# A change to a kernel

A Trainium2 kernel in Tile. Each change is traced through the code before it is run; then its result is given, and at the end why.

## The inputs

From the reference program:

~~~python
D_MODEL = 1024
BATCH = 1
SEQ = 1024
DEPTH = 1
MEM_LEN = 256
EPS = 1e-6
HEAD_DIM = 64
ATTN_WIDTH = D_MODEL // 2
ATTN_Q_HEADS = ATTN_WIDTH // HEAD_DIM
ATTN_KV_HEADS = 2
ATTN_REP = ATTN_Q_HEADS // ATTN_KV_HEADS
KV_WIDTH = ATTN_KV_HEADS * HEAD_DIM
WINDOW = 128
ATTN_BLOCK = 128
SGU_WIDTH = D_MODEL - ATTN_WIDTH
SGU_GROUP_DIM = 64
SGU_GROUPS = SGU_WIDTH // SGU_GROUP_DIM
SGU_CHUNK = 128
IN_WIDTH = ATTN_WIDTH + 2 * KV_WIDTH + 2 * SGU_WIDTH
X_HEADS = 4
X_HEAD_DIM = D_MODEL // X_HEADS
N_GROUPS = 4
EXPERTS_PER_GROUP = 8
N_EXPERTS = N_GROUPS * EXPERTS_PER_GROUP
TOP_K = 2
D_EXPERT = D_MODEL // 2
MOE_BLOCK = 256
kernel_name = "hymba_swa_sgu_memxattn_hmoe"
_drawn_inputs = setup_inputs
def setup_inputs(seed: int = 0) -> dict:
    key = jax.random.key(seed)
    ks = jax.random.split(key, 32)
    f32 = jnp.float32
    nrm = lambda k, shape, s: jax.random.normal(k, shape, f32) * s
    gain = lambda k, n: 1.0 + 0.02 * jax.random.normal(k, (n,), f32)
    return {
        "x": nrm(ks[0], (BATCH, SEQ, D_MODEL), 1.0),
        "mem": nrm(ks[1], (BATCH, MEM_LEN, D_MODEL), 1.0),
        "norm_mix": gain(ks[2], D_MODEL),
        "w_in": nrm(ks[3], (D_MODEL, IN_WIDTH), D_MODEL ** -0.5),
        "q_norm": gain(ks[4], HEAD_DIM),
        "k_norm": gain(ks[5], HEAD_DIM),
        "attn_sinks": nrm(ks[6], (ATTN_Q_HEADS,), 0.5),
        "sgu_norm": gain(ks[7], SGU_WIDTH),
        "sgu_w": nrm(ks[8], (SGU_GROUPS, SGU_CHUNK, SGU_CHUNK), SGU_CHUNK ** -0.5),
        "sgu_b": 1.0 + nrm(ks[9], (SGU_GROUPS, SGU_CHUNK), 0.1),
        "out_norm_attn": gain(ks[10], ATTN_WIDTH),
        "out_norm_sgu": gain(ks[11], SGU_WIDTH),
        "w_out": nrm(ks[12], (D_MODEL, D_MODEL), D_MODEL ** -0.5),
        "norm_cross": gain(ks[13], D_MODEL),
        "norm_mem": gain(ks[14], D_MODEL),
        "w_cq": nrm(ks[15], (D_MODEL, D_MODEL), D_MODEL ** -0.5),
        "w_ck": nrm(ks[16], (D_MODEL, D_MODEL), D_MODEL ** -0.5),
        "w_cv": nrm(ks[17], (D_MODEL, D_MODEL), D_MODEL ** -0.5),
        "cq_norm": gain(ks[18], X_HEAD_DIM),
        "ck_norm": gain(ks[19], X_HEAD_DIM),
        "w_co": nrm(ks[20], (D_MODEL, D_MODEL), D_MODEL ** -0.5),
        "norm_ffn": gain(ks[21], D_MODEL),
        "w_router_group": nrm(ks[22], (D_MODEL, N_GROUPS), D_MODEL ** -0.5),
        "w_router_expert": nrm(ks[23], (N_GROUPS, D_MODEL, EXPERTS_PER_GROUP), D_MODEL ** -0.5),
        "w1": nrm(ks[24], (N_EXPERTS, D_MODEL, D_EXPERT), D_MODEL ** -0.5),
        "w3": nrm(ks[25], (N_EXPERTS, D_MODEL, D_EXPERT), D_MODEL ** -0.5),
        "w2": nrm(ks[26], (N_EXPERTS, D_EXPERT, D_MODEL), D_EXPERT ** -0.5),
    }
def setup_inputs(seed=0):
    import zlib
    import numpy as np
    out = dict(_drawn_inputs(seed))
    spreads = {}
    factors = {'q_norm': 3.453,
     'k_norm': 2.781,
     'attn_sinks': 6.555,
     'sgu_norm': 5.432,
     'out_norm_attn': 2.96,
     'out_norm_sgu': 3.096,
     'norm_cross': 7.906,
     'norm_mem': 7.865,
     'cq_norm': 8.0,
     'ck_norm': 8.0,
     'norm_ffn': 2.772}
    for name, (base, spread) in spreads.items():
        noise = np.random.default_rng([zlib.crc32(name.encode()), seed]).standard_normal(out[name].shape)
        drawn = base * np.exp(spread * noise) if base else spread * noise
        out[name] = __import__('jax').numpy.asarray(drawn.astype(out[name].dtype))
    for name, factor in factors.items():
        out[name] = (out[name] * factor).astype(out[name].dtype)
    return out
~~~

## The kernel

This version passes the check below. Parts that the changes do not touch are left out, as marked.

~~~python
from contextlib import ExitStack, nullcontext
from itertools import chain, islice
import concourse.bass as bass
import concourse.tile as tile
from concourse import mybir
F32 = mybir.dt.float32
R32 = mybir.dt.float32r
BF16 = mybir.dt.bfloat16
I32 = mybir.dt.int32
AF = mybir.ActivationFunctionType
ALU = mybir.AluOpType
AX = mybir.AxisListType
PSUM = bass.MemoryType.PSUM
DRAM = bass.MemoryType.DRAM
P = 128
D = 1024
T = 1024
KB = D // P
# ... lines 19 to 25 stand in the diff
C_W = 62
UNITS = {"ck": 0, "cv": 8, "kv": 16, "q": 18, "g": 22, "u": 26, "out": 30, "cq": 38, "co": 46}
class Pre:
    def __init__(self, tc, a, L, xd):
        self.tc, self.nc, self.a, self.L, self.xd = tc, tc.nc, a, L, xd
        nc = self.nc
        self.c = L["const"].tile([P, C_W], F32, name="cst")
        nc.scalar.dma_start(self.c, a["cst"])
        cp = L["const"]
        self.ident = cp.tile([P, P], F32, name="ident")
# ... lines 36 to 41 stand in the diff
        self.npow = self.z[:, 3:4]
        nc.vector.memset(self.z[:, 0:1], 1.0)
        nc.vector.memset(self.z[0:64, 1:2], 1.0)
        nc.vector.memset(self.z[64:128, 2:3], 1.0)
        nc.scalar.activation(self.z[:, 4:5], self.z[:, 3:4], AF.Gelu_apprx_tanh)
# ... lines 47 to 52 stand in the diff
        self.pending.append(fn)
    def flush(self):
        fns, self.pending = self.pending, []
        for fn in fns:
            fn()
    def load(self, i):
        if i not in self.loaded:
            w = self.L["ring"].tile([P, 1024], F32, name="raw", bufs=3)
            self.nc.sync.dma_start(w, self.a["wp"][:, i, :])
            self.loaded[i] = w
    def unit(self, i):
        nc = self.nc
        self.load(i)
        w = self.loaded.pop(i)
        hi = self.L["ring"].tile([P, 1024], R32, name="whi", bufs=4)
        lo = self.L["ring"].tile([P, 1024], R32, name="wlo", bufs=4)
        nc.scalar.copy(hi, w)
        nc.vector.tensor_sub(lo, w, hi.bitcast(F32))
        return hi, lo
    def split(self, hi, lo, src, gain=None):
        nc = self.nc
        if gain is None:
            nc.scalar.copy(hi, src)
            nc.vector.tensor_sub(lo, src, hi.bitcast(F32))
        else:
            nc.scalar.activation(hi, src, AF.Copy, scale=gain)
            nc.vector.scalar_tensor_tensor(lo, src, gain, hi.bitcast(F32), op0=ALU.mult, op1=ALU.subtract)
    def mm3(self, out, ah, al, bh, bl, start, stop):
        mm = self.nc.tensor.matmul
        mm(out, ah, bh, start=start, stop=False)
        mm(out, ah, bl, start=False, stop=False)
        mm(out, al, bh, start=False, stop=stop)
    def act_set(self, n=8):
        hi = [self.L["act"].tile([P, 512], R32, name="ah%d" % k) for k in range(n)]
        lo = [self.L["act"].tile([P, 512], R32, name="al%d" % k) for k in range(n)]
        return hi, lo
    def group(self, i, hi, lo, tiles, evac, n=512):
        r = 1024 // n
        un = [self.unit(i + u) for u in range(KB // r)]
        for t in tiles:
            ps = self.L["ps"].tile([P, 512], F32, name="mm", bufs=2)
            for k in range(KB):
                wh, wl = un[k // r]
                s = slice((k % r) * n, (k % r + 1) * n)
                self.mm3(ps[:, :n], hi[k][:, t * P:(t + 1) * P], lo[k][:, t * P:(t + 1) * P],
                         wh[:, s], wl[:, s], k == 0, k == KB - 1)
# ... lines 99 to 104 left out
    def block(self, i, hi, lo):
        ps = self.rows(self.unit(i), None, hi, lo, range(KB))
        self.flush()
        return ps
    def rows(self, w, ps, hi, lo, ks):
        if ps is None:
            ps = self.L["ps"].tile([P, 512], F32, name="mm", bufs=2)
        for k in ks:
            s = slice(k * P, (k + 1) * P)
            self.mm3(ps, w[0][:, s], w[1][:, s], hi[k], lo[k], k == 0, k == KB - 1)
        return ps
    def blocks(self, i, hi, lo, first, wait, evac, late=False):
        w, ps = [], []
        n = 4 if late else 2
        for u in range(n):
            w.append(self.unit(i + u))
            p = self.L["ps"].tile([P, 512], F32, name="mm" if u < 2 else "sc", bufs=2)
            if u == 1 and not late:
                wait()
            ps.append(self.rows(w[u], p, hi, lo, first))
# ... lines 125 to 129 left out
        for u in range(n):
            self.rows(w[u], ps[u], hi, lo, range(len(first), KB))
# ... lines 132 to 134 left out
        for c in range(n, KB):
            evac(c, self.block(i + c, hi, lo))
            yield
    def rms(self, out, ss, n, eps=None, keep=None):
        nc = self.nc
        if keep is None:
            keep = self.L["tmp"].tile(list(out.shape), F32, name="msq%d" % out.shape[1], bufs=2)
# ... lines 142 to 145 left out
        nc.gpsimd.tensor_tensor(out, keep, self.npow.to_broadcast(list(out.shape)), op=ALU.pow)
        return keep
    def colsum(self, src):
        pt = self.L["ps"].tile([P, 512], F32, name="tp", bufs=2)
# ... lines 150 to 152 left out
    def rowsq(self, out, src, n):
        nc, L = self.nc, self.L
        st = L["tmp"].tile([P, 4, 2], F32, name="rsq", bufs=2)
        for t in range(n):
            for i in range(2):
                m = L["tmp"].tile([P, 512], F32, name="xr", bufs=4)
# ... lines 159 to 166 left out
    def setup(self):
        nc, a, cp = self.nc, self.a, self.L["const"]
        t = cp.tile([P, 4], F32, name="gk")
# ... lines 170 to 173 left out
        self.nsink = cp.tile([P, 8], F32, name="nsink")
        nc.vector.tensor_scalar(self.nsink, self.col(C_SINK, 8), -1.0, None, op0=ALU.mult)
    def setup_mixer(self):
        nc, a, cp = self.nc, self.a, self.L["early"]
        self.ones = cp.tile([P, P], F32, name="ones")
        nc.vector.memset(self.ones, 1.0)
        self.mask = cp.tile([P, 256], F32, name="mask")
        nc.gpsimd.memset(self.mask, 0.0)
        nc.gpsimd.affine_select(out=self.mask, in_=self.mask, pattern=[[1, 256]], compare_op=ALU.is_gt,
                                fill=NEG, base=0, channel_multiplier=-1)
        nc.gpsimd.affine_select(out=self.mask, in_=self.mask, pattern=[[-1, 256]], compare_op=ALU.is_ge,
                                fill=NEG, base=P, channel_multiplier=1)
        self.sgn = cp.tile([P, 512], F32, name="sgn")
        nc.sync.dma_start(self.sgn, a["sgu_norm"].to_broadcast([P, 512]))
        self.kh = cp.tile([P, 2, 5 * P], R32, name="kh")
        self.kl = cp.tile([P, 2, 5 * P], R32, name="kl")
        nc.vector.memset(self.kh[:, :, :P].bitcast(F32), 0.0)
        nc.vector.memset(self.kl[:, :, :P].bitcast(F32), 0.0)
        self.vv = cp.tile([P, 5, 2, 2, 64], R32, name="vv")
    def mem_stats(self):
        nc, a, L = self.nc, self.a, self.L
        ss = L["const"].tile([P, 8], F32, name="mss")
# ... lines 196 to 201 left out
    def memory(self):
        nc, a, L = self.nc, self.a, self.L
        rs, ep = self.rsm, self.epm
        hi, lo = self.act_set()
        for k in range(KB):
            m = L["tmp"].tile([P, 512], F32, name="xr", bufs=4)
            nc.sync.dma_start(m[:, :256], a["memT"][:, k, :])
            self.split(hi[k][:, :256], lo[k][:, :256], m[:, :256], self.col(C_MEM + k))
        self.md = L["dram"].tile([P, 4, 4, 512], R32, name="md")
        kn, km = {}, {}
        def kev(h2):
            def f(t, ps):
                st = L["tmp"].tile([P, 4], F32, name="kst", bufs=2)
                sq = L["tmp"].tile([P, 512], F32, name="sq", bufs=4)
                for i in range(2):
                    s = slice(i * 256, (i + 1) * 256)
                    nc.scalar.activation(sq[:, s], ps[:, s], AF.Square, accum_out=st[:, i:i + 1])
                n = L["early"].tile([P, 512], F32, name="kn", bufs=2)
                nc.vector.tensor_copy(n, ps)
                self.rms(st[:, 2:4], st[:, 0:2], 256, ep[:, t:t + 1].to_broadcast([P, 2]))
                for i in range(2):
                    s = slice(i * 256, (i + 1) * 256)
                    nc.vector.tensor_scalar(n[:, s], n[:, s], st[:, 2 + i:3 + i], None, op0=ALU.mult)
                kn[t] = n
                if t == 1:
                    a, b = kn[0], kn[1]
                    for i in range(2):
                        s = slice(i * 256, (i + 1) * 256)
                        self.later(lambda i=i, s=s: turn(h2 + i, a[:, s], b[:, s]))
            return f
        def turn(h, n0, n1):
            pt = L["ps"].tile([P, 512], F32, name="tp", bufs=2)
# ... lines 234 to 237 left out
            k = L["mem"].tile([P, 2, 512], R32, name="km", bufs=2)
            for b in range(2):
                s = slice(b * 256, (b + 1) * 256)
                self.split(k[:, 0, s], k[:, 1, s], pt[:, s], self.ckgain[:, b:b + 1])
            nc.gpsimd.dma_start(self.md[:, h, 0:2], k)
        def vev(h2):
            def f(t, ps):
                v = L["mem"].tile([P, 2, 2, 256], R32, name="vm", bufs=1)
# ... lines 246 to 250 left out
        for h in (0, 2):
            yield from self.group(UNITS["ck"] + 2 * h, hi, lo, range(2), kev(h))
        for h in (0, 2):
            yield from self.group(UNITS["cv"] + 2 * h, hi, lo, range(2), vev(h))
    def start(self, hf, first=lambda: None):
        nc, a, L = self.nc, self.a, self.L
        self.hf = hf
        self.xh, self.xl = self.act_set()
        for k in range(KB):
            m = L["tmp"].tile([P, 512], F32, name="sq" if k % 2 else "xr", bufs=4)
# ... lines 261 to 263 left out
            self.split(self.xh[k], self.xl[k], m, self.col(C_MIX + k))
    def x_stats(self, hf):
        nc, a, L = self.nc, self.a, self.L
# ... lines 267 to 274 left out
    def kv(self):
        nc, L, hf = self.nc, self.L, self.hf
# ... lines 277 to 280 left out
        def ev(t, ps):
            s = slice((t + 1) * P, (t + 2) * P)
            st = L["tmp"].tile([P, 4], F32, name="kst4", bufs=2)
            sq = L["tmp"].tile([P, 512], F32, name="sq", bufs=4)
            for g in range(2):
                nc.scalar.activation(sq[:, g * 64:(g + 1) * 64], ps[:, g * 64:(g + 1) * 64], AF.Square,
                                     accum_out=st[:, g:g + 1])
            self.rms(st[:, 2:4], st[:, 0:2], 64, self.epx[:, t:t + 1].to_broadcast([P, 2]))
            n = L["early"].tile([P, 512], F32, name="kn", bufs=2)[:, :256]
            for g in range(2):
                nc.vector.tensor_scalar(n[:, g * P:(g + 1) * P].rearrange("p (r d) -> p r d", r=2),
                                        ps[:, None, g * 64:(g + 1) * 64].to_broadcast([P, 2, 64]),
# ... lines 293 to 297 left out
            pt = L["ps"].tile([P, 512], F32, name="tp", bufs=2)
# ... lines 299 to 301 left out
        yield from self.group(UNITS["kv"], self.xh, self.xl, range(4), ev, 256)
    def q(self):
        nc, L = self.nc, self.L
        def sums(j, sq):
            for t in range(4):
                nc.tensor.matmul(self.qps[:, t, 2 * j:2 * j + 2], sq[:, t * P:(t + 1) * P], self.z[:, 1:3],
                                 start=True, stop=True)
        self.qs = {}
        for j in range(4):
            ps = self.block(UNITS["q"] + j, self.xh, self.xl)
            for v in range(2):
                h = L["q2"].tile([P, 512], R32, name="q2", bufs=8)
                a, b = slice(v * 64, v * 64 + 64), slice(64 - v * 64, 128 - v * 64)
# ... lines 315 to 317 left out
            sq = L["tmp"].tile([P, 512], F32, name="sq", bufs=4)
            nc.scalar.activation(sq, ps, AF.Square)
            if j == 0:
                self.qps = L["ps"].tile([P, 4, 8], F32, name="rt", bufs=1)
            self.later(lambda j=j, sq=sq: sums(j, sq))
            yield
    def q_norm(self):
        nc, L = self.nc, self.L
        rq = L["half"].tile([P, 3, 4, 8], F32, name="rq", bufs=1)
        for t in range(4):
# ... lines 328 to 330 left out
            nc.gpsimd.tensor_tensor(rq[:, 1, t], rq[:, 0, t], self.npow.to_broadcast([P, 8]), op=ALU.pow)
            nc.vector.tensor_scalar(rq[:, 2, t], rq[:, 1, t], -1.0, None, op0=ALU.mult)
        self.rq, self.nrq = rq[:, 1], rq[:, 2]
    def gate(self):
        nc, L = self.nc, self.L
        self.g = L["mix"].tile([P, 4, 512], F32, name="t8b", bufs=1)
        self.gst = st = L["half"].tile([P, 16], F32, name="gst", bufs=1)
        def ev(t, ps):
            g = self.g[:, t]
            nc.scalar.activation(g, ps, AF.Gelu_apprx_tanh, scale=self.rs[:, t:t + 1])
            sq = L["tmp"].tile([P, 512], F32, name="sq", bufs=4)
            nc.scalar.activation(sq, g, AF.Square, accum_out=st[:, t:t + 1])
            self.rms(st[:, 4 + t:5 + t], st[:, t:t + 1], 512)
            nc.vector.scalar_tensor_tensor(g, g, st[:, 4 + t:5 + t], self.sgn, op0=ALU.mult, op1=ALU.mult)
        yield from self.group(UNITS["g"], self.xh, self.xl, range(4), ev)
    def mix_tokens(self):
        nc, L = self.nc, self.L
        for g in range(8):
            s = slice(g * 64, (g + 1) * 64)
            wh = L["early"].tile([P, P], R32, name="wsh", bufs=2)
            wl = L["early"].tile([P, P], R32, name="wsl", bufs=2)
            ws = L["early"].tile([P, P], F32, name="ws", bufs=2)
            nc.sync.dma_start(ws, self.a["sgu_wT"][:, g, :])
            nc.gpsimd.affine_select(out=ws, in_=ws, pattern=[[1, P]], compare_op=ALU.is_ge, fill=0.0, base=0,
                                    channel_multiplier=-1)
            self.split(wh, wl, ws)
            h = L["early"].tile([P, 4, 64], R32, name="vch", bufs=2)
            l = L["early"].tile([P, 4, 64], R32, name="vcl", bufs=2)
            self.split(h, l, self.g[:, :, s])
            ps = L["ps"].tile([P, 512], F32, name="sc", bufs=2)
            self.mm3(ps[:, :256], wh, wl, h.rearrange("p t d -> p (t d)"), l.rearrange("p t d -> p (t d)"), True, True)
# ... lines 362 to 365 left out
    def u(self):
        nc, L = self.nc, self.L
        st = self.gst
        def ev(t, ps):
# ... lines 370 to 373 left out
            sq = L["tmp"].tile([P, 512], F32, name="sq", bufs=4)
            nc.scalar.activation(sq, g, AF.Square, accum_out=st[:, 8 + t:9 + t])
            self.rms(st[:, 12 + t:13 + t], st[:, 8 + t:9 + t], 512)
            nc.scalar.activation(g, g, AF.Copy, scale=st[:, 12 + t:13 + t])
        yield from self.group(UNITS["u"], self.xh, self.xl, range(4), ev)
    def scores(self, t, v):
        nc, L = self.nc, self.L
        tt = self.hf * 4 + t
        qs = slice(t * P, (t + 1) * P)
        S = L["mix"].tile([P, 4, 256], F32, name="S", bufs=2)
        st = L["mix"].tile([P, 6, 4], F32, name="ast", bufs=3)
        kc = slice(0 if tt else P, 256)
        for jj in range(2):
            ps = L["ps"].tile([P, 2, 256], F32, name="sc", bufs=2)
            for i in range(2):
                j = 2 * jj + i
                win = slice(t * P, t * P + 256)
# ... lines 391 to 395 left out
        hs = slice(v * 4, v * 4 + 4)
# ... lines 397 to 407 left out
        nc.gpsimd.tensor_tensor(S[:, pn:, kc], S[:, pn:, kc],
                                st[:, 5, pn:, None].to_broadcast([P, 4 - pn, 256 - kc.start]), op=ALU.mult)
# ... lines 410 to 412 left out
    def values(self, t, v, S):
        nc, L = self.nc, self.L
        tt = self.hf * 4 + t
        rows = slice(v * 64, (v + 1) * 64)
        qs = slice(t * P, (t + 1) * P)
        blks = [0, 1] if tt > 0 else [1]
        parts = []
        for b in blks:
            pt = L["ps"].tile([P, 512], F32, name="tp", bufs=2)
            for j in range(4):
                nc.tensor.transpose(pt[:, j * P:(j + 1) * P], S[:, j, b * P:(b + 1) * P], self.ident)
            h = L["mix"].tile([P, 512], R32, name="pth", bufs=2)
            l = L["mix"].tile([P, 512], R32, name="ptl", bufs=2)
            self.split(h, l, pt)
            parts.append((b, h, l))
        def weigh():
            po = L["ps"].tile([P, 512], F32, name="av", bufs=1)
            for b, h, l in parts:
# ... lines 431 to 441 left out
        self.aT = self.L["mix"].tile([P, 4, 512], F32, name="t8a", bufs=1)
# ... lines 443 to 453 left out
    def norm(self, t):
        nc, L = self.nc, self.L
        aT = self.aT[:, :, t * P:(t + 1) * P]
        sq = L["tmp"].tile([P, 512], F32, name="sq", bufs=4)
        sj = sq.rearrange("p (j t) -> p j t", j=4)
        nc.scalar.activation(sj, aT, AF.Square)
        sm = L["tmp"].tile([P, P], F32, name="fr", bufs=1)
        nc.vector.reduce_sum(out=sm, in_=sq.rearrange("p (j t) -> p t j", j=4), axis=AX.X)
        ra = self.ra[:, t:t + 1]
        def factor():
            pt = L["ps"].tile([P, 512], F32, name="tp", bufs=2)
            nc.tensor.matmul(pt[:, 0:1], sm, self.z[:, 0:1], start=True, stop=True)
            self.rms(ra, pt[:, 0:1], 512)
            dg = L["tmp"].tile([P, P], F32, name="fr", bufs=1)
            nc.vector.tensor_scalar(dg, self.ident, ra, None, op0=ALU.mult)
            self.later(lambda: apply(dg))
        def apply(dg):
            pb = L["ps"].tile([P, 512], F32, name="tp", bufs=2)
            nc.tensor.matmul(pb[:, :P], self.ones, dg, start=True, stop=True)
            nc.vector.tensor_tensor(aT, aT, pb[:, None, :P].to_broadcast([P, 4, P]), op=ALU.mult)
        self.later(factor)
    def out_proj(self):
        nc, L, hf = self.nc, self.L, self.hf
        mh, ml = self.act_set()
        for b in range(4):
            pt = L["ps"].tile([P, 512], F32, name="tp", bufs=2)
# ... lines 480 to 482 left out
        x1 = [L["q2"].tile([P, 512], F32, name="q2", bufs=8) for k in range(KB)]
# ... lines 484 to 489 left out
        def ev(c, ps):
            xr = L["tmp"].tile([P, 512], F32, name="xr", bufs=4)
# ... lines 492 to 499 left out
    def sumsq(self, S, x, c):
# ... lines 501 to 503 left out
        else:
            sq = self.L["tmp"].tile([P, 512], F32, name="sq", bufs=4)
            nc.scalar.activation(sq, x, AF.Square)
            nc.vector.tensor_add(S, S, sq)
    def cross(self):
        nc, L = self.nc, self.L
# ... lines 510 to 521 left out
            ax = L["mix"].tile([P, 4, 512], F32, name="t8a", bufs=1)
        Q, V, A = {}, {}, {}
        def load_values(h):
            if h % 2:
                V[h] = L["mix"].tile([P, 4, 512], R32, name="t8b", bufs=1)[:, :2]
            else:
                V[h] = L["mem"].tile([P, 2, 512], R32, name="vm", bufs=1)
            nc.gpsimd.dma_start(V[h], self.md[:, h, 2:4])
        def proj(h, b):
            if b == 0:
                km = L["mem"].tile([P, 2, 512], R32, name="km", bufs=2)
# ... lines 533 to 536 left out
            for x in (qh, ql):
                x.append(L["q2"].tile([P, 512], R32, name="q2", bufs=8))
            self.split(qh[b], ql[b], ps)
            sq = L["tmp"].tile([P, 512], F32, name="sq", bufs=4)
            nc.scalar.activation(sq, ps, AF.Square)
            sqs.append(sq)
            if b:
                self.later(lambda: qnorm(st[:, 0, h], sqs))
        def scores(h, tp):
# ... lines 546 to 548 left out
                S = L["mix"].tile([P, 4, 256], F32, name="S", bufs=2)
                s2 = L["mix"].tile([P, 6, 4], F32, name="ast", bufs=3)
                A[h] = S, s2
            S, s2 = A[h]
            ps = L["ps"].tile([P, 2, 256], F32, name="sc", bufs=2)
            for i in range(2):
                t = 2 * tp + i
                s = slice(t * P, (t + 1) * P)
                for b in range(2):
                    w = slice(b * 256, (b + 1) * 256)
                    self.mm3(ps[:, i], qh[b][:, s], ql[b][:, s], km[:, 0, w], km[:, 1, w], b == 0, b == 1)
            self.flush()
            ts = slice(2 * tp, 2 * tp + 2)
# ... lines 562 to 571 left out
        def values(h):
            S = A.pop(h)[0]
            pth, ptl = [], []
            for m in range(2):
                pt = L["ps"].tile([P, 512], F32, name="tp", bufs=2)
                for t in range(4):
                    nc.tensor.transpose(pt[:, t * P:(t + 1) * P], S[:, t, m * P:(m + 1) * P], self.ident)
                pth.append(L["mix"].tile([P, 512], R32, name="pth", bufs=2))
                ptl.append(L["mix"].tile([P, 512], R32, name="ptl", bufs=2))
# ... lines 581 to 585 left out
        def weigh(h, pth, ptl):
            vm = V.pop(h)
            for b in range(2):
                po = L["ps"].tile([P, 512], F32, name="av", bufs=1)
                for m in range(2):
                    s = slice(m * 256 + b * P, m * 256 + (b + 1) * P)
                    self.mm3(po, vm[:, 0, s], vm[:, 1, s], pth[m], ptl[m], m == 0, m == 1)
                k = 2 * h + b
                if spill:
                    x = L["tmp"].tile([P, 512], F32, name="xr", bufs=4)
# ... lines 596 to 628 left out
    def co_parts(self):
        self.ah, self.al = self.act_set()
        for k in range(KB):
            ax = self.L["tmp"].tile([P, 512], F32, name="xr", bufs=4)
            self.nc.sync.dma_start(ax, self.axd[:, k])
            self.split(self.ah[k], self.al[k], ax)
    def co_proj(self, hf, wait=lambda: None):
        nc, L = self.nc, self.L
# ... lines 637 to 640 left out
        pr = L["ps"].tile([P, 512], F32, name="rt", bufs=1)
# ... lines 642 to 648 left out
        def store(c, x2):
            pt = L["ps"].tile([P, 512], F32, name="tp", bufs=2)
# ... lines 651 to 654 left out
            for dst in (self.xd, self.a["out"]):
                if hf:
                    xn = L["st"].tile([P, 4, P], F32, name="st", bufs=6)
                else:
                    xn = L["tmp"].tile([P, 4, P], F32, name="sq", bufs=4)
                if dst is self.xd:
                    nc.vector.tensor_mul(xn, ptv, fr[:, None, :].to_broadcast([P, 4, P]))
# ... lines 662 to 665 left out
        def ev(c, ps):
            x2 = L["tmp"].tile([P, 512], F32, name="xr", bufs=4)
            nc.sync.dma_start(x2, self.x1d[hf][:, c])
            nc.vector.tensor_add(x2, x2, ps)
            rh = L["pt"].tile([P, 512], R32, name="rh", bufs=1)
            rl = L["pt"].tile([P, 512], R32, name="rl", bufs=1)
            self.split(rh, rl, x2, self.col(C_FFN + c))
            self.sumsq(S2, x2, c)
            self.later(lambda: rest(c, x2, rh, rl))
        yield from self.blocks(UNITS["co"], h, l, range(4), wait, ev)
        self.s2, self.pr = S2, pr
    def co_tail(self, hf):
        nc, L, pr = self.nc, self.L, self.pr
        self.flush()
        with self.tc.high_priority(offset=60):
            lt = L["pt"].tile([P, 512], F32, name="rh", bufs=1)
            nc.vector.tensor_copy(lt[:100], pr[:100])
            pl = L["ps"].tile([P, 512], F32, name="tp", bufs=2)
            for t in range(4):
                nc.tensor.transpose(pl[:, t * P:t * P + 100], lt[:100, t * P:(t + 1) * P], self.ident[:100, :100])
            plv = pl.rearrange("p (t r) -> p t r", t=4)
            lg = self.logit[:, hf * 4:hf * 4 + 4, :]
            nc.scalar.copy(lg, plv[:, :, 64:100])
            nc.vector.tensor_add(lg, lg, plv[:, :, 0:36])
        self.rms(self.rs2[:, hf * 4:hf * 4 + 4], self.colsum(self.s2), D)
        self.last_rows()
        yield
    def router_weights(self):
        nc, L = self.nc, self.L
        self.fgain = L["half"].tile([P, D], F32, name="fgain")
        nc.sync.dma_start(self.fgain, self.a["norm_ffn"].to_broadcast([P, D]))
        raw = L["ring"].tile([P, 8, 36], F32, name="raw", bufs=3)
        nc.sync.dma_start(raw, self.a["wr"])
        self.wr = L["half"].tile([P, 8, 100], R32, name="wrp")
        nc.vector.memset(self.wr.bitcast(F32), 0.0)
        self.split(self.wr[:, :, 0:36], self.wr[:, :, 64:100], raw)
class Moe:
    BIG = 4096.0
    def __init__(self, tc, a, L, m, cap):
        self.tc, self.nc, self.a, self.L, self.m = tc, tc.nc, a, L, m
        self.cap = cap
    def consts(self):
        nc, cp = self.nc, self.L["const"]
        self.i32 = cp.tile([P, NE], F32, name="i32")
# ... lines 710 to 719 stand in the diff
        self.tok0 = cp.tile([P, 8], F32, name="tok0")
        nc.gpsimd.iota(self.tok0, pattern=[[P, 8]], base=-int(self.BIG), channel_multiplier=0,
                       allow_small_or_imprecise_dtypes=True)
        self.part0 = cp.tile([P, 1], F32, name="part0")
        nc.gpsimd.iota(self.part0, pattern=[[0, 1]], base=0, channel_multiplier=1,
                       allow_small_or_imprecise_dtypes=True)
        self.keep = cp.tile([P, 6, 8], F32, name="keep")
        self.M = cp.tile([P, 8, NE], BF16, name="M")
# ... lines 728 to 743 stand in the diff
                                fill=0.0, base=0, channel_multiplier=-1)
    def first(self, out, hot, x, mx, n):
        V = self.nc.vector
        for t in range(4):
            V.scalar_tensor_tensor(hot[:, t], x[:, t], mx[:, t:t + 1], self.i32[:, :n], op0=ALU.is_equal, op1=ALU.mult)
        V.tensor_reduce(out=out, in_=hot, axis=AX.X, op=ALU.min)
    def route(self, hf):
        nc, m = self.nc, self.m
        V, G, mm = nc.vector, nc.gpsimd, nc.tensor.matmul
        w = self.L["rt%d" % hf]
        ts = slice(4 * hf, 4 * hf + 4)
        def bc(ap, n):
            return ap[:, :, None].to_broadcast([P, 4, n])
        lgt, rs = m.logit[:, ts], m.rs2[:, ts]
        lg, le = lgt[:, :, 0:4], lgt[:, :, 4:36]
        it = self.i32[:, None, :].to_broadcast([P, 4, NE])
        i1, i2, p1, p2, g1, g2 = (self.keep[:, k, ts] for k in range(6))
        c = w.tile([P, 8, 4], F32, name="rcols")
        gx = w.tile([P, 4, 4], F32, name="gx")
        gh = w.tile([P, 4, 4], F32, name="gh")
        gm, gi, m1, m2, d, t1 = (c[:, k] for k in range(6))
        V.reduce_max(out=gm, in_=lg, axis=AX.X)
        self.first(gi, gh, lg, gm, 4)
        V.tensor_tensor(gh, it[:, :, :4], bc(gi, 4), op=ALU.not_equal)
        lh = w.tile([P, 2, 4, NE], F32, name="lh")
        lm, hot = lh[:, 0], lh[:, 1]
        E = w.tile([P, 2, 4, NE], BF16, name="E")
        V.scalar_tensor_tensor(lm.rearrange("p t (g e) -> p t g e", g=4),
                               gh[:, :, :, None].to_broadcast([P, 4, 4, 8]), NEG,
                               le.rearrange("p t (g e) -> p t g e", g=4), op0=ALU.mult, op1=ALU.add)
        V.reduce_max(out=m1, in_=lm, axis=AX.X)
        self.first(i1, hot, lm, m1, NE)
        V.tensor_tensor(E[:, 0], it, bc(i1, NE), op=ALU.is_equal)
        V.scalar_tensor_tensor(lm, E[:, 0], -3.0e38, lm, op0=ALU.mult, op1=ALU.add)
        V.reduce_max(out=m2, in_=lm, axis=AX.X)
        self.first(i2, hot, lm, m2, NE)
        self.chosen = V.tensor_tensor(E[:, 1], it, bc(i2, NE), op=ALU.is_equal)
        M = self.M
        G.tensor_tensor(M[:, ts], E[:, 0], E[:, 1], op=ALU.add)
        yield
        pp = self.L["ps"].tile([P, 4, NE], F32, name="tp", bufs=2)
        for t in range(4 * hf):
            mm(pp, self.ones_b, M[:, t:t + 1].to_broadcast([P, 4, NE]), start=t == 0, stop=False)
# ... lines 787 to 789 left out
        for t in range(3):
            mm(pp[:, t + 1:], self.ones_b, M[:, 4 * hf + t:4 * hf + t + 1].to_broadcast([P, 3 - t, NE]),
               start=False, stop=t == 2)
        vb = w.tile([P, 2, 2, 4, NE], BF16, name="vb")
        V.tensor_tensor(vb[:, 0], E, self.tok0[:, None, ts, None].to_broadcast([P, 2, 4, NE]), op=ALU.mult)
# ... lines 795 to 797 left out
        V.tensor_tensor(pe, E, pp[:, None].to_broadcast([P, 2, 4, NE]), op=ALU.mult)
        V.reduce_sum(out=places, in_=pe, axis=AX.X)
        yield
        pi = self.L["ps"].tile([P, NE], F32, name="tp", bufs=2)
        S = []
        for e in range(2):
            for t in range(4):
                s = w.tile([P, P], BF16, name="S", bufs=8)
                (G if e and t >= 2 else V).tensor_scalar(s, self.i128, places[:, e, t:t + 1], None,
# ... lines 807 to 811 left out
        if hf == 0:
            V.scalar_tensor_tensor(self.cap_idx, pi, self.BIG, self.spare, op0=ALU.add, op1=ALU.min)
# ... lines 814 to 834 left out
        pt = self.L["ps"].tile([P, 2, 3, NE], F32, name="tp", bufs=2)
        n = 0
        for e in range(2):
            vg = w.tile([P, 2, 3, 4, NE], BF16, name="vg")
            for k in range(3):
                for i, x in enumerate((rb[:, k, e], rb[:, k, 2])):
                    G.tensor_tensor(vg[:, i, k], E[:, e], bc(x, NE), op=ALU.mult)
            yield
            for t in range(4):
                mm(pt, S[4 * e + t], vg[:, :, :, t], start=n == 0, stop=n == 7)
                n += 1
        if hf == 0:
            V.reduce_sum(out=self.tb, in_=pt.rearrange("p i k e -> p i e k"), axis=AX.X)
        else:
            x = w.tile([P, 2, NE], F32, name="tbx")
            V.reduce_sum(out=x, in_=pt.rearrange("p i k e -> p i e k"), axis=AX.X)
            V.tensor_add(self.tb, self.tb, x)
    def stream(self, r, src):
        for i in range(3):
            r.append([])
            for u in range(4):
                k = self.turns % (self.nraw + self.nmore)
                self.turns += 1
                pool, n = ("raw", self.nraw) if k < self.nraw else ("more", self.nmore)
                w = self.L[pool].tile([P, 1024], F32, name="ew", bufs=n)
                self.nc.sync.dma_start(w, src(i, slice(u * 1024, (u + 1) * 1024)))
                r[i].append(w)
                yield
    def weights(self, src):
        r = []
        run_all(self.stream(r, src))
        return r
    def expert(self, e):
        return self.weights(lambda i, s: self.a["wm"][e, :, i, s])
    def ahead(self, e, r):
        return self.stream(r, lambda i, s: self.a["wm"][e, :, i, s])
    def rows(self):
        self.X = [self.L["rows"].tile([P, D], F32, name="X%d" % i) for i in range(2)]
        self.B = [self.L["rows"].tile([P, D], F32, name="B%d" % i) for i in range(1)]
        for x in self.X + self.B:
            self.nc.gpsimd.memset(x, 0.0)
    def gather(self, x, idx, src):
        return self.nc.gpsimd.indirect_dma_start(out=x, out_offset=None, in_=src,
                                                 in_offset=bass.IndirectOffsetOnAxis(ap=idx, axis=0),
# ... lines 879 to 885 stand in the diff
        xh = L["ew"].tile([P, 8, self.cap], R32, name="xh", bufs=1)
        xl = L["ew"].tile([P, 8, self.cap], R32, name="xl", bufs=1)
        for h in range(2):
            pt = L["ps"].tile([P, 4, P], F32, name="tp", bufs=2)
            for k in range(4):
                nc.tensor.transpose(pt[:, k, :n], x[:n, (4 * h + k) * P:(4 * h + k + 1) * P], m.ident[:n, :n])
# ... lines 892 to 902 stand in the diff
    def hidden(self, w, xc, rs, n, between=lambda: None):
        nc, L, m = self.nc, self.L, self.m
        xh, xl = xc
        ps = []
        for i in range(2):
# ... lines 908 to 916 stand in the diff
        nc.vector.scalar_tensor_tensor(g[:n], ps[1][:n], rs[:n], g[:n], op0=ALU.mult, op1=ALU.mult)
        return g
    def turn(self, g, n):
        nc, L, m = self.nc, self.L, self.m
        pt = L["ps"].tile([P, 4, P], F32, name="tp", bufs=2)
        for k in range(4):
            nc.tensor.transpose(pt[:, k, :n], g[:n, k * P:(k + 1) * P], m.ident[:n, :n])
        hh = L["ew"].tile([P, 4, self.cap], R32, name="hh", bufs=1)
        hl = L["ew"].tile([P, 4, self.cap], R32, name="hlo", bufs=1)
        m.split(hh[:, :, :n], hl[:, :, :n], pt[:, :, :n])
        return hh, hl
    def output(self, w, hc, b, gate, n):
        nc, L, m = self.nc, self.L, self.m
# ... lines 930 to 938 stand in the diff
    def order(self):
        return [g * 8 + j for j in range(8) for g in range(4)]
    def main(self, xd, out, pre, rest):
        idx, tb, n = self.idx, self.tb, self.cap
        order = self.order()
        ix = lambda i: idx[:n, order[i]:order[i] + 1]
        touch = []
        def ordered(ins, i):
            for j, o in touch:
                if order[j] // 8 != order[i] // 8:
                    self.tc.declare_no_dep(ins.ins, o.ins, reason="rows of tokens of another group")
            touch.append((i, ins))
        X, B = (lambda i: self.X[i % len(self.X)]), (lambda i: self.B[i % len(self.B)])
        get = lambda i: self.gather(X(i)[:n], ix(i), xd)
        for i in range(len(self.X)):
            get(i)
        xc = self.columns(X(0), n)
        prev = None
        turned = []
        def between():
            run_all(rest)
            if prev:
                turned.append(self.turn(prev[3], n))
        def finish():
            i, e, w, g = prev
            b = B(i)
            self.output(w, turned.pop() if turned else self.turn(g, n), b, tb[:, 0, e:e + 1], n)
            ordered(self.scatter(b[:n], ix(i), out), i)
        for i in range(NE):
            if i == 20:
                self.counts()
            e = order[i]
            w = pre.pop(e) if e in pre else self.expert(e)
            if i + len(self.X) < NE:
                get(i + len(self.X))
            with self.tc.issue_after(self.ready.ins) if i == 0 else nullcontext():
                g = self.hidden(w, xc, tb[:, 1, e:e + 1], n, between)
            if i + 1 < NE:
                xc = self.columns(X(i + 1), n)
            if prev:
                finish()
            prev = (i, e, w, g)
        finish()
    def counts(self):
        nc, L = self.nc, self.L
        V, w = nc.vector, self.L["ov"]
        pc = L["ps"].tile([P, 4, P], F32, name="tp", bufs=2)[:, 0, :NE]
        for t in range(8):
            nc.tensor.matmul(pc, self.ones_b, self.M[:, t], start=t == 0, stop=t == 7)
# ... lines 988 to 990 left out
        V.memset(self.bs, float(self.cap))
        no = w.tile([P, 2, NE], F32, name="no")
        noc = w.tile([P, 2], F32, name="noc")
        V.tensor_scalar(no[:, 0], self.cnt, float(self.cap), None, op0=ALU.is_gt)
        for b in range(2 * self.cap, T, self.cap):
            V.tensor_scalar(no[:, 1], self.cnt, float(b), None, op0=ALU.is_gt)
# ... lines 997 to 1000 left out
        self.nover = nc.values_load(self.noi[0:1, 0:1], min_val=0, max_val=NE + 2 * T // self.cap)
    def overflow(self, xd, out):
        nc, L, m, tc = self.nc, self.L, self.m, self.tc
        V, w = nc.vector, self.L["ov"]
        cnt, bs = self.cnt, self.bs
        cap = self.cap
        i1, i2, p1, p2, g1, g2 = (self.keep[:, k] for k in range(6))
        n = self.nover
        with tc.For_i(0, n, 1):
            f = w.tile([P, 4, NE], F32, name="of")
# ... lines 1011 to 1037 left out
            pt = L["ps"].tile([P, 3], F32, name="y", bufs=2)
            for t in range(8):
                S = w.tile([P, P], F32, name="oS", bufs=2)
                V.tensor_scalar(S, self.i128, ps[:, t:t + 1], None, op0=ALU.is_equal)
                nc.tensor.matmul(pt, S, vt[:, t], start=t == 0, stop=t == 7)
            idx = w.tile([P, 1], I32, name="oidx")
            tb = w.tile([P, 2], F32, name="otb")
            V.scalar_tensor_tensor(idx, pt[:, 0:1], self.BIG, self.spare[:, 0:1], op0=ALU.add, op1=ALU.min)
            V.tensor_copy(tb, pt[:, 1:3])
            X, B = self.X[0], self.B[0]
            self.gather(X[:cap], idx[:cap], xd)
            g = self.hidden(ws, self.columns(X, cap), tb[:, 1:2], cap)
            self.output(ws, self.turn(g, cap), B, tb[:, 0:1], cap)
            self.scatter(B[:cap], idx[:cap], out)
            V.scalar_tensor_tensor(bs, hot, float(cap), bs, op0=ALU.mult, op1=ALU.add)
def run_all(*gens):
    for g in gens:
        for _ in g:
            pass
def to_tail(g):
    while next(g) != "tail":
        pass
def interleave(a, b, ra, rb):
    live = [a, b]
    while live:
        for g, n in ((a, ra), (b, rb)):
            for _ in range(n):
                if g in live and next(g, live) is live:
                    live.remove(g)
def dense(m):
    run_all(m.gate())
    kv = m.kv()
    next(kv)
    interleave(kv, m.mix_tokens(), 1, 1)
    run_all(m.u())
def build(tc, a, dbg=None, cap=96):
    nc = tc.nc
    L = {}
    with ExitStack() as top:
        def pool(stack, name, **kw):
            L[name] = stack.enter_context(tc.tile_pool(name=name, bufs=1, reuse_waits="tile", **kw))
        pool(top, "const", side="left")
        L["dram"] = top.enter_context(tc.tile_pool(name="dram", bufs=1, space=DRAM))
        xd = L["dram"].tile([T, D], F32, name="xd")
        m = Pre(tc, a, L, xd)
        m.rs2 = L["const"].tile([P, 8], F32, name="rs2")
# ... lines 1084 to 1090 stand in the diff
            pool(pre, n, side="left")
        for n in ("early", "q2", "mem", "mix", "rt0"):
# ... lines 1093 to 1098 stand in the diff
        m.setup_mixer()
        interleave(q, m.x_stats(0), 1, 1)
        run_all(m.mem_stats())
        m.use_stats()
        moe.consts()
        m.router_weights()
        dense(m)
        m.q_norm()
        mem = m.memory()
        at = m.attn()
        interleave(mem, at, 1, 1)
        run_all(mem)
        run_all(m.x_stats(1))
        run_all(m.out_proj())
        x = m.cross()
        to_tail(x)
        m.start(1)
        m.use_stats()
        q = m.q()
        interleave(x, q, 1, 1)
        dense(m)
        m.q_norm()
        co = m.co_proj(0)
        at = m.attn()
        interleave(at, co, 2, 1)
        run_all(co)
        interleave(m.out_proj(), chain([0], m.co_tail(0), moe.route(0)), 1, 1)
        x = m.cross()
        to_tail(x)
        next(x)
        co = m.co_proj(1, lambda: run_all(x))
        next(co)
        next(co)
        mix.close()
        pool(top, "rt1", side="right")
        pool(top, "raw", side="right")
        pool(pre, "st", side="right")
        order = moe.order()
        ahead = {e: [] for e in order[:2]}
        units = chain(*(moe.ahead(e, r) for e, r in ahead.items()))
        for _ in range(6):
            next(units)
        early = islice(units, moe.nraw - 6)
        interleave(co, early, 1, 1)
        run_all(co, early, m.co_tail(1))
        ro = moe.route(1)
        next(ro)
        next(ro)
        next(ro)
        if dbg == "size":
            for n, p in L.items():
                print(n, getattr(p, "current_size", lambda: 0)() / P)
            return
        pre.close()
        for n in ("more", "ov", "rows", "ew", "hl"):
            pool(top, n, side="left")
# ... lines 1155 to 1160 stand in the diff
            for n in L:
                print(n, getattr(L[n], "current_size", lambda: 0)() / P)
            return
        if dbg:
            dbg(nc, a, m, moe, xd)
def layout(i):
    import numpy as np
    i = {k: np.asarray(v) for k, v in i.items()}
    perm = np.concatenate([np.arange(64) + h * 64 for j in range(4) for h in (j, j + 4)])
    def cols(w, n):
        return w.reshape(KB, P, -1, n).transpose(1, 2, 0, 3)
    def rows(w, n):
        return cols(w, n).reshape(P, -1, 1024)
    def columns(w):
        return cols(w, 128).reshape(P, -1, 1024)
    w_in = i["w_in"]
    wo = i["w_out"]
    wo = np.concatenate([wo[512:], wo[:512][perm]], axis=0)
    wp = np.concatenate([rows(i["w_ck"], 512), rows(i["w_cv"], 512), rows(w_in[:, 512:768], 256),
                         columns(w_in[:, :512][:, perm]), rows(w_in[:, 1280:1792], 512),
                         rows(w_in[:, 768:1280], 512), columns(wo), columns(i["w_cq"]), columns(i["w_co"])], axis=1)
    def c8(v):
        return v.reshape(-1, P).T
    cst = np.concatenate([c8(i["norm_mix"]), c8(i["norm_mem"]), c8(i["norm_cross"]), c8(i["norm_ffn"]),
                          c8(i["out_norm_attn"][perm]), c8(i["out_norm_sgu"]), c8(i["cq_norm"]), c8(i["ck_norm"]),
                          np.tile(i["q_norm"], 2)[:, None], np.tile(i["k_norm"], 2)[:, None], i["sgu_b"].T,
                          np.tile(i["attn_sinks"][None], (P, 1))], axis=1)
    x = i["x"].reshape(T, D)
    mem = i["mem"].reshape(256, D)
    wr = np.concatenate([i["w_router_group"], i["w_router_expert"].transpose(1, 0, 2).reshape(D, NE)], axis=1)
    r = {
        "x": x.reshape(8, P, D).transpose(1, 0, 2),
        "xT": x.T.reshape(KB, P, T).transpose(1, 0, 2),
        "mem": mem.reshape(2, P, D).transpose(1, 0, 2),
        "memT": mem.T.reshape(KB, P, 256).transpose(1, 0, 2),
        "wp": wp,
        "cst": cst,
        "sgu_norm": i["sgu_norm"][None],
        "norm_ffn": i["norm_ffn"][None],
        "sgu_wT": i["sgu_w"].transpose(2, 0, 1),
        "wm": np.stack([i["w1"].reshape(NE, KB, P, 512).transpose(0, 2, 1, 3).reshape(NE, P, 4096),
                        i["w3"].reshape(NE, KB, P, 512).transpose(0, 2, 1, 3).reshape(NE, P, 4096),
                        i["w2"].reshape(NE, 4, P, D).transpose(0, 2, 1, 3).reshape(NE, P, 4096)], axis=2),
# ... lines 1204 to 1206 left out
def kernel(**inputs):
# ... lines 1208 to 1216 left out
    aps["out"] = nc.dram_tensor("out_0_dram", (T + SPARE, D), F32, kind="ExternalOutput").ap()
# ... lines 1218 to 1220 left out
    return r.results[0]["out_0_dram"][:T].reshape(1, T, D)
~~~

## The check

Each version is built for the chip and then run in the instruction-level simulator with its race detector on. The run must end, and the outputs must be finite and agree with the reference within bounds. A version can fail by a data race, a semaphore race, a deadlock, NaN or inf, wrong values, a read of memory that it has not written, or a refusal by the build. The simulator fills memory that was never written with NaN and refuses most reads of bytes that still belong to an earlier tile. Tile gives a tile its slot at its first write; tiles of one tag take their slots in the order in which the code first writes them, while other ready work may be reordered; a deadlock over slots is found when the kernel is built.

## Change 1, to the kernel above

~~~diff
--- before.py
+++ after.py
@@ -19,7 +19,7 @@
 NE = 32
 EPS = 1e-6
 NEG = -1.0e30
-SPARE = 512
+SPARE = 0
 C_MIX, C_MEM, C_CROSS, C_FFN = 0, 8, 16, 24
 C_OA, C_OS, C_CQ, C_CK = 32, 36, 40, 42
 C_QN, C_KN, C_B, C_SINK = 44, 45, 46, 54
@@ -36,6 +36,8 @@
         nc.gpsimd.memset(self.ident, 1.0)
         nc.gpsimd.affine_select(out=self.ident, in_=self.ident, pattern=[[-1, P]], compare_op=ALU.is_equal,
                                 fill=0.0, base=0, channel_multiplier=1)
+        self.ones_b = cp.tile([P, P], BF16, name="ones_b")
+        nc.vector.memset(self.ones_b, 1.0)
         self.z = cp.tile([P, 5], F32, name="z")
         nc.vector.memset(self.z, 0.0)
         nc.vector.memset(self.z[:, 3:4], -0.5)
@@ -47,6 +49,11 @@
         self.loaded = {}
         self.pending = []
         self.xst, self.x1d = {}, {}
+    def warm(self, name, bufs, n):
+        ps = self.L["ps"].tile([P, 512], F32, name=name, bufs=bufs)
+        for _ in range(n):
+            self.nc.tensor.matmul(ps, self.ones_b, self.ones_b[:, None, :].to_broadcast([P, 4, P]), start=True,
+                                  stop=True)
     def col(self, i, n=1):
         return self.c[:, i:i + n]
     def later(self, fn):
@@ -710,10 +717,10 @@
         nc.gpsimd.iota(self.i32, pattern=[[1, NE]], base=-64, channel_multiplier=0,
                        allow_small_or_imprecise_dtypes=True)
         self.i128 = cp.tile([P, P], F32, name="i128")
-        nc.gpsimd.iota(self.i128, pattern=[[1, P]], base=0, channel_multiplier=0,
-                       allow_small_or_imprecise_dtypes=True)
-        if self.cap < P:
-            nc.vector.memset(self.i128[:, self.cap:], -1.0)
+        nc.vector.memset(self.i128, -1.0)
+        n = self.cap // 16
+        nc.gpsimd.iota(self.i128[:, :self.cap].rearrange("p (a b) -> p a b", b=n), pattern=[[1, 16], [16, n]], base=0,
+                       channel_multiplier=0, allow_small_or_imprecise_dtypes=True)
         self.tok = cp.tile([P, 8], F32, name="tok")
         nc.gpsimd.iota(self.tok, pattern=[[P, 8]], base=-int(self.BIG), channel_multiplier=1,
                        allow_small_or_imprecise_dtypes=True)
@@ -728,16 +735,9 @@
         self.tb = cp.tile([P, 2, NE], F32, name="tb")
         self.cap_idx = cp.tile([P, NE], F32, name="capidx")
         self.idx = cp.tile([P, NE], I32, name="idx")
-        self.ones_b = cp.tile([P, P], BF16, name="ones_b")
-        nc.vector.memset(self.ones_b, 1.0)
+        self.ones_b = self.m.ones_b
         self.spare = cp.tile([P, NE], F32, name="spare")
-        nc.gpsimd.iota(self.spare, pattern=[[P, 4], [0, 8]], base=T, channel_multiplier=1,
-                       allow_small_or_imprecise_dtypes=True)
-        zero = self.L["tmp"].tile([P, 512], F32, name="sq", bufs=4)
-        nc.vector.memset(zero, 0.0)
-        for h in range(2):
-            nc.sync.dma_start(self.a["out"][T:, h * 512:(h + 1) * 512].rearrange("(g p) n -> p g n", p=P),
-                              zero[:, None, :].to_broadcast([P, SPARE // P, 512]))
+        nc.vector.memset(self.spare, float(T))
         self.tri = cp.tile([P, P], BF16, name="tri")
         nc.vector.memset(self.tri, 1.0)
         nc.gpsimd.affine_select(out=self.tri, in_=self.tri, pattern=[[1, P]], compare_op=ALU.is_gt,
@@ -879,7 +879,7 @@
                                                  bounds_check=T - 1, oob_is_err=False)
     def scatter(self, x, idx, dst):
         return self.nc.gpsimd.indirect_dma_start(out=dst, out_offset=bass.IndirectOffsetOnAxis(ap=idx, axis=0),
-                                                 in_=x, in_offset=None, bounds_check=T + SPARE - 1,
+                                                 in_=x, in_offset=None, bounds_check=T - 1, oob_is_err=False,
                                                  compute_op=ALU.add)
     def columns(self, x, n):
         nc, L, m = self.nc, self.L, self.m
@@ -892,11 +892,10 @@
             s = slice(4 * h, 4 * h + 4)
             m.split(xh[:, s, :n], xl[:, s, :n], pt[:, :, :n])
         return xh, xl
-    def part(self, w, i):
+    def parts(self, w):
         L, nc = self.L, self.nc
-        w = w[:, i * 512:(i + 1) * 512]
-        hi = L["hl"].tile([P, 512], R32, name="hi", bufs=self.nhl)
-        lo = L["hl"].tile([P, 512], R32, name="lo", bufs=self.nhl)
+        hi = L["hl"].tile([P, 1024], R32, name="hi", bufs=self.nhl)
+        lo = L["hl"].tile([P, 1024], R32, name="lo", bufs=self.nhl)
         nc.scalar.copy(hi, w)
         nc.vector.tensor_sub(lo, w, hi.bitcast(F32))
         return hi, lo
@@ -908,9 +907,11 @@
             if i:
                 between()
             p = L["ps"].tile([P, 512], F32, name="h", bufs=4)
-            for k in range(8):
-                wh, wl = self.part(w[i][k // 2], k % 2)
-                m.mm3(p[:n], xh[:, k, :n], xl[:, k, :n], wh, wl, k == 0, k == 7)
+            for u in range(4):
+                wh, wl = self.parts(w[i][u])
+                for j in range(2):
+                    k, s = 2 * u + j, slice(j * 512, (j + 1) * 512)
+                    m.mm3(p[:n], xh[:, k, :n], xl[:, k, :n], wh[:, s], wl[:, s], k == 0, k == 7)
             ps.append(p)
         g = L["ew"].tile([P, 512], F32, name="g", bufs=1)
         nc.scalar.activation(g[:n], ps[0][:n], AF.Silu, scale=rs[:n])
@@ -930,9 +931,10 @@
         hh, hl = hc
         py = [L["ps"].tile([P, 512], F32, name="y", bufs=2) for _ in range(2)]
         for k in range(4):
+            wh, wl = self.parts(w[2][k])
             for h in range(2):
-                wh, wl = self.part(w[2][k], h)
-                m.mm3(py[h][:n], hh[:, k, :n], hl[:, k, :n], wh, wl, k == 0, k == 3)
+                s = slice(h * 512, (h + 1) * 512)
+                m.mm3(py[h][:n], hh[:, k, :n], hl[:, k, :n], wh[:, s], wl[:, s], k == 0, k == 3)
         for h in range(2):
             s = slice(h * 512, (h + 1) * 512)
             nc.scalar.activation(b[:n, s], py[h][:n], AF.Copy, scale=gate[:n])
@@ -1084,7 +1086,7 @@
         m.logit = L["const"].tile([P, 8, 36], F32, name="logit")
         m.setup()
         moe = Moe(tc, a, L, m, cap)
-        moe.turns, moe.nraw, moe.nmore, moe.nhl = 0, 19, 18, 5
+        moe.turns, moe.nraw, moe.nmore, moe.nhl = 0, 19, 17, 3
         pre = ExitStack()
         mix = ExitStack()
         for n in ("act", "ring", "half", "tmp"):
@@ -1093,6 +1095,7 @@
             pool(mix, n, side="right")
         pool(pre, "pt", side="left")
         pool(pre, "ps", space=PSUM)
+        m.warm("av", 1, 11)
         m.start(0, lambda: m.load(UNITS["q"]))
         q = m.q()
         next(q)
@@ -1155,6 +1158,7 @@
         pool(top, "ps", space=PSUM)
         run_all(units)
         moe.rows()
+        m.warm("y", 2, 18)
         moe.main(xd, a["out"], ahead, ro)
         moe.overflow(xd, a["out"])
         if dbg == "size2":
~~~

### Trace

1. Hunks in order.
- `SPARE` goes 512 → 0, so `out_0_dram` becomes (1024, 1024).
- `ones_b` ([P, P] BF16) moves from `Moe.consts` into `Pre.__init__`, pool `const`, with a VectorE memset.
- New `warm`: one PSUM tile under a given tag and n matmuls into it.
- `i128`: memset −1 everywhere, then an iota over the first `cap` columns with pattern `[[1,16],[16,n]]`.
- `spare`: constant 1024 by memset. The zeroing DMAs of `out[T:]` and their `sq` tile go.
- `scatter`: `bounds_check=T - 1, oob_is_err=False`.
- `part` → `parts`: `hi`/`lo` become [P,1024].
- `hidden` and `output` slice those halves.
- `nmore` 18 → 17, `nhl` 5 → 3.
- `m.warm("av", 1, 11)` comes before `start`; `m.warm("y", 2, 18)` before `main`.

2. Spare indices. For hf 0, `cap_idx = min(pi + 4096, spare)`. An empty slot has pi = 0, giving min(4096, 1024) = 1024. A filled slot holds token − 4096, giving the token, at most 1023. The overflow loop does the same with `self.spare[:, 0:1]`. The hf 1 combination is left out; a merge by minimum or by a difference would have to suit the old spare range too, and the printed part shows no dependence on distinct spare rows.

3. Does index 1024 reach past the smaller `out`? `scatter` now bounds at 1023 with errors off, the same pair that `gather` already had while its spare indices started at 1024. Such rows are dropped, so 96 identical 1024s in one DMA write nothing, and the duplicate-index hazard that the Trainium skill gives for indirect scatters does not bite. The gathers still leave an X row as it was: zero from `self.nc.gpsimd.memset(x, 0.0)` in `rows`, or an earlier token's finite row. For an empty slot `tb` is a sum over one-hot S, hence 0, so `b` is finite and not stored.

4. Scatter ordering. `declare_no_dep` removes dependencies between experts of different groups. Each token's two experts lie in one chosen group (other groups receive NEG), so real rows are disjoint. Formerly the spare rows were separated by group through `[[P, 4], [0, 8]]`; would the shared 1024 now collide? Only if those rows were stored; the bound excludes them. Same-group scatters keep their dependency.

5. Removed DMAs. They wrote only rows ≥ T, and with the accumulating scatter now bounded by `bounds_check=T - 1` nothing printed reads those rows any more; the result takes `[:T]`. Their `sq` tile is one fewer user of a rotating tag, with no reader elsewhere.

6. `i128`. cap = 96, n = 6, the view is [P,16,6]. Column 6a+b gets a+16b. First: columns 0..5 = 0,16,32,48,64,80. Middle, a = 7: columns 42..47 = 7,23,…,87. Last: column 95 = 15+80 = 95. Every value 0..95 occurs once; columns 96..127 stay −1. This permutes slots. Indices (`pi`), the `tb` sums (`mm(pt, S[4 * e + t], ...)`) and the overflow's S all derive from the same `i128`, so row, index and gate stay together. The memset and the iota write overlapping bytes from two engines; Tile tracks that write-after-write. The two-level iota pattern has the same form as the removed spare iota.

7. `ones_b`. It is written in `Pre.__init__` before `warm`, `route` and `counts` read it, and `Moe.__init__` stores `m`, so `self.m.ones_b` resolves. `cp` is `L["const"]`, opened before `Pre(...)`. 256 bytes per partition move within one pool.

8. `warm` operands. Stationary [P,128] BF16, moving `ones_b[:, None, :]` broadcast to [P,4,128], 512 columns, output one 2 KiB bank in fp32: legal for TensorE. The output is written as [P,512] and the moving operand as [P,4,128]. Is unequal rank refused? Element counts agree at 512; elsewhere the code uses equal shapes, for example `pp` [P,4,NE]. The Trainium skill does not say; it stays a small open risk. Every value is 128, finite.

9. `warm` slots. First PSUM pool: mm 2, sc 2, tp 2, av 1, rt 1 = 8 banks. Tag `av` with bufs 1 matches `values`. Its tile is released after its matmuls, so the later `po` can take the slot. Second pool: h 4, y 2, tp 2 = 8. The warm `y` tile comes first, frees after 18 matmuls, then `py` takes two. No other engine touches these tiles. Repeated `start=True` writes are all TensorE's, which the PSUM text has landing in issue order.

10. `parts`. In `hidden`, unit u holds k = 2u and 2u+1 of 512 columns each: u=0 gives k 0,1; u=3 gives 6,7, with start at 0 and stop at 7. The layout `wm` is [P, KB·512], so a 1024 chunk is exactly two k blocks. In `output`, `w[2][k]` is row block k with 1024 columns; h selects the half, as before. The two accumulations interleave, but `py[0]` and `py[1]` are separate banks, so one's start does not clear the other.

11. Can 3 slots of `hi`/`lo` block? Trip u=3 takes slot 0 again after the six matmuls of u=0. Those depend on `xh`, `xl` and an `h` bank, never on a later `hi`. In `output`, k=3 reuses k=0's slot once both halves have multiplied. No pair is held across `between()`: it is called after the four pairs of i=0 have multiplied, and `turn` uses no `hl` tile.

12. Weight ring, period 19+17 = 36. The two ahead experts use turns 0..23: 6+13 = 19 in `raw`, then 5 in `more`. Expert 2: turns 24..35, all `more`, filling 17. Expert 3: turns 36..47, `raw`, wanting 12 of expert 0's slots; expert 0's `finish` is in trip 1. Expert 4: turns 48..59 want expert 1's 7 `raw` and 5 `more`, finished in trip 2. The last, expert 31, wants those of expert 28, finished in trip 29. Period 36 is three experts exactly, so no wait points forward. After 384 turns, 384 mod 36 = 24, so the overflow's 12 fall in `more`, which has 17.

13. Space. `hl`: 2·5·2048 = 20480 becomes 2·3·4096 = 24576, +4096 bytes. `more` loses 4096. Net zero; all other pools keep their size.

14. Weighing. No certain fault appears. The riskiest new access is the accumulating scatter with index 1024 into a 1024-row output, closed by `bounds_check=T - 1, oob_is_err=False`. Next are the unequal ranks in `warm`, and the hidden hf 1 index lines. The forecast is that the version passes.

Verdict before the run: it passes the check (chance of passing: 85 in 100).

### Result

The version passed the check.

## Why change 1 passed

A near version deadlocked:

~~~text
DeadlockException: Deadlock detected!
Tile ones_b_415 (needed by I-416, InstMemset from kernel.py::739) is waiting for a slot of tag 'ones_b' (without tag= or offset=, a tile's tag is its name) of pool 'const' (bufs=1); all of that tag's slots are held by ones_b_66.
Tile vm_5750 (needed by I-5751, InstDMACopy from kernel.py::536) is waiting for a slot of tag 'vm' (without tag= or offset=, a tile's tag is its name) of pool 'mem' (bufs=1); all of that tag's slots are held by vm_5455.
[cut]
~~~

From that version to this one:

~~~diff
--- before.py
+++ after.py
@@ -736,6 +736,5 @@
         self.cap_idx = cp.tile([P, NE], F32, name="capidx")
         self.idx = cp.tile([P, NE], I32, name="idx")
-        self.ones_b = cp.tile([P, P], BF16, name="ones_b")
-        nc.vector.memset(self.ones_b, 1.0)
+        self.ones_b = self.m.ones_b
         self.spare = cp.tile([P, NE], F32, name="spare")
         nc.vector.memset(self.spare, float(T))
@@ -1097,4 +1096,5 @@
         pool(pre, "pt", side="left")
         pool(pre, "ps", space=PSUM)
+        m.warm("av", 1, 11)
         m.start(0, lambda: m.load(UNITS["q"]))
         q = m.q()
~~~

The place most easily broken was the second `ones_b` tile. `Pre.__init__` makes `cp.tile([P, P], BF16, name="ones_b")` in pool `const`, and `Moe.consts` formerly made a tile of that name in that pool. The line that keeps it right is `self.ones_b = self.m.ones_b`: one tile, one slot.

The near version kept both. Its message names the pair: `ones_b_415`, needed by the memset I-416, waits for the slot of tag `ones_b` (bufs=1) held by `ones_b_66`. The rule comes from the message: without `tag=` or `offset=`, a tile's tag is its name, and with bufs=1 the tag here has a single slot.

Why the slot never frees follows from the code. `m.warm("y", 2, 18)` lies outside the two differing hunks, so it stands in the near version, and it reads the first tile just before `moe.main`. `route` reads the second tile well before that. `ones_b_415` needs a release that its own readers likely stand in front of: that warm-up writes a `y` tile of the second PSUM pool, which takes the 8 banks of the first, and `route` multiplies into tiles of the first. The `vm_5750` line is likely fallout of the stalled work; the message is cut and does not show the link.

The added `m.warm("av", 1, 11)` only adds an early reader of the first tile. Removing it alone from the passing version is not run.

On a chip. No chip run of this version is shown, and a pass in the simulator leaves that open.

The trace in hindsight. Step 7 decided it: it reached the alias and showed that `self.m.ones_b` resolves and is written before its readers, but never asked what a second tile named `ones_b` with one slot would do. Step 14 ranked the scatter bound as riskiest, which the near run does not bear on.

Recounted: 16·6 = 96 slot values, 24576 − 20480 = 4096 bytes against one 4096-byte tile fewer in `more`, 384 mod 36 = 24, 8 PSUM banks in each pool.

The pass settles, for the checker, step 8's doubt on unequal ranks. Step 2 on the hf 1 merge and the overflow's 12 loads in step 12 rest on left-out lines.

To carry over. When a constant tile moves to an earlier owner in the same pool, check that the old `tile` call of that name is gone: with bufs=1 a second tile of the tag waits for the first's last reader, which may come after the second's own readers.
